# A change to a kernel

A Trainium2 kernel in raw Bass. Each change is traced through the code before it is run; then its result is given, and at the end why.

## The inputs

From the reference program:

~~~python
D_MODEL = 1024
BATCH = 1
SEQ = 256
DEPTH = 2
DEC_BATCH = 8
DEC_SEQ = 8
PAST_LEN = 256
PAGE_SIZE = 128
N_RET_LAYERS = DEPTH // 2
N_MOBA_LAYERS = DEPTH - N_RET_LAYERS
RET_HEADS = 4
RET_DK = D_MODEL // RET_HEADS
RET_DV = 2 * RET_DK
RET_VW = RET_HEADS * RET_DV
RET_CHUNK = 128
ROPE_BASE = 10000.0
MOBA_HEADS = 8
MOBA_HD = D_MODEL // MOBA_HEADS
MOBA_W = MOBA_HEADS * MOBA_HD
MOBA_BLOCK = 256
MOBA_TOPK = 3
MOBA_Q_BLOCK = 64
REL_BUCKETS = 32
REL_MAX_DIST = 128
EPS = 1e-6
kernel_name = "yoco_retention_moba_step"
_drawn_inputs = setup_inputs
def setup_inputs(seed: int = 0) -> dict:
    key = jax.random.key(seed)
    ks = jax.random.split(key, 20)
    n_pages = PAST_LEN // PAGE_SIZE
    n_used = DEC_BATCH * n_pages
    n_phys = n_used + n_used // 4
    def nrm(k, shape, scale):
        return jax.random.normal(k, shape, jnp.float32) * scale
    def gain(k, shape):
        return 1.0 + 0.02 * jax.random.normal(k, shape, jnp.float32)
    ret_in_w = 2 * RET_HEADS * RET_DK + 2 * RET_VW
    return {
        "x_prompt": nrm(ks[0], (BATCH, SEQ, D_MODEL), 1.0),
        "x_sample": nrm(ks[1], (DEC_BATCH, DEC_SEQ, D_MODEL), 1.0),
        "state_ret": nrm(ks[2], (N_RET_LAYERS, DEC_BATCH, RET_HEADS, RET_DK, RET_DV), RET_DK ** -0.5),
        "cache_k": nrm(ks[3], (n_phys, PAGE_SIZE, MOBA_HEADS, MOBA_HD), 1.0),
        "cache_v": nrm(ks[4], (n_phys, PAGE_SIZE, MOBA_HEADS, MOBA_HD), 1.0),
        "page_table": jax.random.permutation(ks[5], n_phys)[:n_used].reshape(DEC_BATCH, n_pages).astype(jnp.int32),
        "ret_norm_w": gain(ks[6], (N_RET_LAYERS, D_MODEL)),
        "ret_w_in": nrm(ks[7], (N_RET_LAYERS, D_MODEL, ret_in_w), D_MODEL ** -0.5),
        "ret_gn_w": gain(ks[8], (N_RET_LAYERS, RET_HEADS, RET_DV)),
        "ret_w_out": nrm(ks[9], (N_RET_LAYERS, RET_VW, D_MODEL), RET_VW ** -0.5),
        "kv_norm_w": gain(ks[10], (D_MODEL,)),
        "w_kv": nrm(ks[11], (D_MODEL, 2 * MOBA_W), D_MODEL ** -0.5),
        "k_norm_w": gain(ks[12], (MOBA_HD,)),
        "moba_norm_w": gain(ks[13], (N_MOBA_LAYERS, D_MODEL)),
        "moba_w_in": nrm(ks[14], (N_MOBA_LAYERS, D_MODEL, 2 * MOBA_W), D_MODEL ** -0.5),
        "q_norm_w": gain(ks[15], (N_MOBA_LAYERS, MOBA_HD)),
        "moba_w_out": nrm(ks[16], (N_MOBA_LAYERS, MOBA_W, D_MODEL), MOBA_W ** -0.5),
        "rel_bias": nrm(ks[17], (REL_BUCKETS, MOBA_HEADS), 0.5),
    }
def setup_inputs(seed=0):
    import zlib
    import numpy as np
    out = dict(_drawn_inputs(seed))
    spreads = {}
    factors = {'ret_gn_w': 5.472,
     'kv_norm_w': 2.907,
     'k_norm_w': 3.073,
     'moba_norm_w': 8.0,
     'q_norm_w': 8.0}
    for name, (base, spread) in spreads.items():
        noise = np.random.default_rng([zlib.crc32(name.encode()), seed]).standard_normal(out[name].shape)
        drawn = base * np.exp(spread * noise) if base else spread * noise
        out[name] = __import__('jax').numpy.asarray(drawn.astype(out[name].dtype))
    for name, factor in factors.items():
        out[name] = (out[name] * factor).astype(out[name].dtype)
    return out
~~~

## The kernel

This version passes the check below. Parts that the changes do not touch are left out, as marked.

~~~python
import math
from contextlib import ExitStack
import numpy as np
import concourse.bass as bass
from concourse import mybir
F32 = mybir.dt.float32
F32R = mybir.dt.float32r
I32 = mybir.dt.int32
ALU = mybir.AluOpType
ACT = mybir.ActivationFunctionType
AX = mybir.AxisListType
P = 128
D = 1024
KT = D // P
TP, TS = 256, 64
T = TP + TS
NSEQ, NEW = 8, 8
RH, DK, DV = 4, 256, 512
MH, HD = 8, 128
PAST, PAGE = 256, 128
NPG = PAST // PAGE
EPS = 1e-6
MASKED = -1e30
BUCKETS, MAX_DIST = 32, 128
CW = 2048
RAW = 3
NST = 8
NCP = 4
FAR = PAST + NEW - 1
LINE = 392
TOK = [(0, P), (P, P), (TP, TS)]
PAIRED = ("rv", "mk", "mv", "mo")
TILES = {"rq": 2, "rk": 2, "rv": 3, "rg": 2, "ro": 2, "mq": 2, "mk": 3, "mv": 3, "mg": 2, "mo": 3}
LOG_DECAY = [math.log1p(-(2.0 ** (-5 - h))) for h in range(RH)]
C_COS, C_SIN = 0, T
C_DS = 2 * T
C_QD = C_DS + RH * TS
C_KDP = C_QD + RH * TS
C_KDS = C_KDP + 2 * RH
C_SB = C_KDS + RH
C_DT = C_SB
C_N = C_DT + RH * TP
def shape_constants():
    half = DK // 2
    inv = np.float32(10000.0) ** (-np.arange(half, dtype=np.float32) / half)
    pos = np.concatenate([np.arange(TP), PAST + np.tile(np.arange(NEW), NSEQ)]).astype(np.float32)
# ... lines 47 to 64 left out
    eye = np.concatenate([np.eye(P), np.ones((P, P)), np.where(own, 0, MASKED)], axis=1)
# ... lines 66 to 73 left out
def kp_banks(n):
    return (6, 7) if n % 2 else (3, 4)
def sb_bank(pair):
    return (6, 3, 5, 5)[pair]
def tile_order(kind, a, b):
    return (2, 0, 1) if (kind, a, b) == ("mo", 1, 1) else tuple(range(TILES[kind]))
def make_schedule():
    chunks, steps, use, used = [], [], {}, [0] * 8
    def fill(bank, *key):
        use[(*key, bank)] = used[bank]
        used[bank] += 1
# ... lines 85 to 89 left out
        paired, n = kind in PAIRED, TILES[kind]
# ... lines 91 to 141 left out
    def states(h):
        return [[], [("XC", h, 0), ("UP", h, 0)], [("UP", h, 1)], [("XC", h, 1), ("UP", h, 2)], [("UP", h, 3)], [],
                [("FX", h), ("GNA", h), ("SG", h)], [("US", h)], [("SS", h)], [("SR", h), ("SM", h)]]
    for kt in range(KT):
# ... lines 146 to 156 left out
    def halves(g):
        return [(g[2 * n], g[2 * n + 1]) for n in range(len(g) // 2)]
# ... lines 159 to 176 left out
    for kt in range(KT + 1):
# ... lines 178 to 214 left out
        for lag, kind in ((4, "A"), (7, "B"), (9, "C")):
# ... lines 216 to 229 left out
def build(nc, a):
    chunks, steps, use = make_schedule()
    nchunks = len(chunks)
    ctx = ExitStack()
    with ctx:
        def sb(name, shape, dt=F32, stack=ctx):
            return stack.enter_context(nc.sbuf_tensor(name, shape, dt))
        def sem(name):
            return ctx.enter_context(nc.semaphore(name))
        w_raw = sb("w_raw", [P, RAW, CW])
        w_hi = sb("w_hi", [P, 2, CW], F32R)
        w_lo = sb("w_lo", [P, 2, CW], F32R)
        xT = sb("xT", [P, KT, T])
# ... lines 243 to 250 left out
        eye = sb("eye", [P, 2 * P + 4])
        ident, ones, own = eye[:, 0:P], eye[:, P:2 * P], eye[:, 2 * P:2 * P + 4]
        wcols = sb("wcols", [P, 48])
# ... lines 254 to 257 left out
        W_RET, W_KV, W_MOBA, W_GN, W_Q = 0, 8, 16, 24, 40
        ret = ExitStack()
        def rb(name, shape, dt=F32):
            return sb(name, shape, dt, ret)
# ... lines 262 to 298 left out
        wrow = spare[0:41, 0:P]
# ... lines 300 to 305 left out
        def mb(name, shape, dt=F32):
            return sb(name, shape, dt, moba)
# ... lines 308 to 337 left out
        bank = [ctx.enter_context(nc.psum_tensor(f"bank{i}", [P, 512], F32)) for i in range(8)]
        v_rows = nc.dram_tensor("v_rows", (NSEQ, 4, NEW, DV), F32, kind="Internal").ap()
        k_rows = nc.dram_tensor("k_rows", (NSEQ, 4, NEW, DK), F32, kind="Internal").ap()
        one_line = nc.dram_tensor("bias_line", (MH, LINE), F32, kind="Internal").ap()
        scratch = nc.dram_tensor("bias_lines", (P, MH, LINE), F32, kind="Internal").ap()
        x_loaded = [sem(f"x_loaded{t}") for t in range(3)]
        eye_loaded, wrow_loaded, cst_loaded = sem("eye_loaded"), sem("wrow_loaded"), sem("cst_loaded")
        roots_done, diag_done, wcols_done = sem("roots_done"), sem("diag_done"), sem("wcols_done")
        first_w_loaded, second_w_loaded, silu_done = sem("first_w_loaded"), sem("second_w_loaded"), sem("silu_done")
        w_loaded = [sem(f"w_loaded{i}") for i in range(RAW)]
        w_hi_done, w_lo_done, first_lo_done = sem("w_hi_done"), sem("w_lo_done"), sem("first_lo_done")
        bank_full = [sem(f"bank_full{i}") for i in range(8)]
        bank_read = [sem(f"bank_read{i}") for i in range(8)]
        eps_done = sem("eps_done")
        vp_hi_done, vp_lo_done, kd_hi_done, kd_lo_done = sem("vp_hi_done"), sem("vp_lo_done"), sem("kd_hi_done"), sem("kd_lo_done")
        sq_done, sq_sum_done, pair_sum_done = sem("sq_done"), sem("sq_sum_done"), sem("pair_sum_done")
        unsplit_done = sem("unsplit_done")
        x_hi_done, x_lo_done = sem("x_hi_done"), sem("x_lo_done")
        rot_done = sem("rot_done")
        vs_hi_done, vs_lo_done = sem("vs_hi_done"), sem("vs_lo_done")
        ks_hi_done, ks_lo_done = sem("ks_hi_done"), sem("ks_lo_done")
        v_rows_stored, k_rows_stored = sem("v_rows_stored"), sem("k_rows_stored")
        vq_loaded, kq_loaded = sem("vq_loaded"), sem("kq_loaded")
        dt_loaded = sem("dt_loaded")
        qz_done = sem("qz_done")
        gated_done = sem("gated_done")
        y_done, y_hi_done, y_lo_done = sem("y_done"), sem("y_hi_done"), sem("y_lo_done")
        fin_stored = sem("fin_stored")
# ... lines 366 to 385 left out
        class Steps:
            def __init__(self, eng, s):
                self.eng, self.s, self.n = eng, s, 0
            def __call__(self, ins):
                ins.then_inc(self.s, 1)
                self.n += 1
            def wait(self):
                self.eng.wait_ge(self.s, self.n)
        def await_free(pe, b, *key):
            if use[(*key, b)]:
                pe.wait_ge(bank_read[b], use[(*key, b)])
        def await_full(eng, b, *key):
            eng.wait_ge(bank_full[b], use[(*key, b)] + 1)
        def await_read(eng, b, *key):
            eng.wait_ge(bank_read[b], use[(*key, b)] + 1)
        def await_lo(eng, c, n):
            if c == 0 and n >= 2:
                eng.wait_ge(first_lo_done, n - 1)
            else:
                eng.wait_ge(w_lo_done, 4 * c + n + 1 - (2 if c else 0))
        def await_ks(eng, n):
            if n < 0:
                return
            if n % 8 == 7:
                await_full(eng, 5, "PS", n // 8)
            else:
                eng.wait_ge(ks_done, n + 1 - (n + 1) // 8)
        def window(n, bb):
            return wide[:, n, 24 * bb:24 * bb + 32]
        def x_pieces(c):
            return KT // 2 if chunks[c][0] in PAIRED else KT
        hi_parts = [s for s in steps if s[0] in ("YA", "PG")]
        lo_parts = [s for s in steps if s[0] in ("YB", "PG")]
        def y_hi(*step):
            return 3 * KT + hi_parts.index(step) + 1
        def y_lo(*step):
            return 3 * KT + lo_parts.index(step) + 1
        def await_ret_over(eng):
            for s in range(RH * NSEQ - NST, RH * NSEQ):
                eng.wait_ge(st_stored[s % NST], 16 * (s // NST + 1))
            eng.wait_ge(fin_stored, 16 * RH)
            eng.wait_ge(y_lo_done, RH)
        def qz_at(d):
            flat = qz[:, 256 * d:256 * d + 272].rearrange("p (g x) -> p g x", x=136)
            return flat[:, :, 0:P].rearrange("p g (j m) -> p g j m", m=32)[:, :, :, 0:NEW]
        def y_now(h):
            return raw_qk.ap().rearrange("p a e t -> p (a e) t") if h == 2 else scr[:, 0:4, :]
        def y_parts(h):
            k0 = 4 * (h % 2)
            hi, lo = (ym_hi, ym_lo) if h < 2 else (xn_hi, xn_lo)
            return hi[:, k0:k0 + 4, 0:T], lo[:, k0:k0 + 4, :]
        def up_bank(b, d):
            return (6, 7, 3, 4)[2 * (b % 2) + d]
        def tile_use(kind, i):
            c = [k for k, x in enumerate(chunks) if x[0] == kind and (kind not in PAIRED or x[2])][i // TILES[kind]]
            return next((s[3], *s[:3]) for s in steps if s[:3] == ("TILE", c, i % TILES[kind]))
        def await_chunk_used(eng, c):
            if chunks[c][0] in PAIRED and chunks[c][2] == 0:
                eng.wait_ge(pair_half, sum(x[0] in PAIRED and x[2] == 0 for x in chunks[0:c + 1]))
            else:
                await_full(eng, *next((s[3], *s[:3]) for s in steps if s[:3] == ("TILE", c, TILES[chunks[c][0]] - 1)))
        def chunk_source(c):
            kind, h, i = chunks[c]
            if kind in PAIRED:
                src, off = {"rv": (a["ret_w_in"][0], 2 * RH * DK), "mk": (a["w_kv"], 0), "mv": (a["w_kv"], D),
                            "mo": (a["moba_w_out"][0], 0)}[kind]
                return src.rearrange("(k p) n -> p k n", p=P)[:, KT // 2 * i:KT // 2 * i + KT // 2, off + 512 * h:off + 512 * h + 512]
            if kind[0] == "r" and kind != "ro":
                col = {"rq": h * DK, "rk": RH * DK + h * DK,
                       "rg": 2 * RH * DK + RH * DV + h * DV + i * 256}[kind]
                return a["ret_w_in"][0].rearrange("(k p) n -> p k n", p=P)[:, :, col:col + 256]
            if kind == "ro":
                return a["ret_w_out"][0].rearrange("(k p) n -> p k n", p=P)[:, KT * h:KT * h + KT, 256 * i:256 * i + 256]
            src, off = {"mq": (a["moba_w_in"][0], 0), "mg": (a["moba_w_in"][0], D)}[kind]
            return src.rearrange("(k p) n -> p k n", p=P)[:, :, off + 256 * h:off + 256 * h + 256]
        def chunk_view(buf, c, s):
            return buf[:, s, :].rearrange("p (k n) -> p k n", k=x_pieces(c))
# ... lines 463 to 465 left out
        def out_rows(name):
            p, s = a[f"{name}_prompt"], a[f"{name}_sample"]
            if name != "y":
                p, s = p.rearrange("b t h d -> b t (h d)"), s.rearrange("b t h d -> b t (h d)")
            return [p[0, 0:P], p[0, P:TP], s.rearrange("b t d -> (b t) d")]
# ... lines 471 to 473 left out
        def _(sp):
            n_stored = [0]
            skew = MH * LINE - 1
            def store(dst, src):
                sp.dma_start(dst, src).then_inc(stored, 16)
                n_stored[0] += 16
            def load_chunk(c):
                if c >= nchunks:
                    return
                if c >= RAW:
                    await_lo(sp, c - RAW, 1)
                    await_lo(sp, c - RAW, 3)
                to, src = chunk_view(w_raw, c, c % RAW), chunk_source(c)
                if c == 0:
                    sp.dma_start(to[:, 0:2], src[:, 0:2]).then_inc(first_w_loaded, 16)
                    sp.dma_start(to[:, 2:4], src[:, 2:4]).then_inc(second_w_loaded, 16)
                    to, src = to[:, KT // 2:KT], src[:, KT // 2:KT]
                sp.dma_start(to, src).then_inc(w_loaded[c % RAW], 16)
            def load_state(s):
                if s >= RH * NSEQ:
                    return
                if s >= NST:
                    sp.wait_ge(st_stored[s % NST], 16 * (s // NST))
                elif s < 3:
                    await_full(sp, KT - 1, "X", KT - 1)
                    sp.wait_ge(roots_done, 2)
                sp.dma_start(st[:, s % NST, :].rearrange("p (k e) -> p k e", k=2),
                             st_dram[s % NSEQ, s // NSEQ]).then_inc(st_loaded[s % NST], 16)
            def store_state(s):
                for d in range(2):
                    await_read(sp, up_bank(s, d), "UP", s // NSEQ, s % NSEQ // 2)
                sp.dma_start(st_out[s % NSEQ, s // NSEQ],
                             st[:, s % NST, :].rearrange("p (k e) -> p k e", k=2)).then_inc(st_stored[s % NST], 16)
            def load_pair(pair):
                load_state(2 * pair)
                load_state(2 * pair + 1)
            def store_pair(pair):
                store_state(2 * pair)
                store_state(2 * pair + 1)
            def load_page(n):
                m, vals = n % 16, n >= 16
                if n >= 16 + NCP:
                    sp.wait_ge(pv_done, n - 15 - NCP)
                elif n >= NCP:
                    await_full(sp, kp_banks(n - NCP)[1], "KP", n - NCP)
                page = sp.value_load(pages[0:1, m:m + 1], min_val=0, max_val=a["cache_k"].shape[0] - 1)
                src = a["cache_v"] if vals else a["cache_k"]
                sp.dma_start(cache[:, n % NCP, :], src[bass.ds(page, 1)].rearrange("o p h d -> p (o h d)"))\
                    .then_inc(cache_loaded[n % NCP], 16)
            for t, (c0, m) in enumerate(TOK):
                sp.dma_start(st[0:m, t, :], x_rows[t]).then_inc(x_loaded[t], 16)
                if t == 0:
                    sp.dma_start(eye[:, :], a["c_eye"]).then_inc(eye_loaded, 16)
            sp.wait_ge(wrow_loaded, 16 * 5)
            load_chunk(0)
            load_chunk(1)
            sp.dma_start(cst[:, :], a["c_ret"][:, 0:C_SB]).then_inc(cst_loaded, 16)
            sp.dma_start(dt[:, :], a["c_ret"][:, C_DT:C_DT + TP]).then_inc(dt_loaded, 16)
            sp.dma_start(hot[:, :], a["c_hot"]).then_inc(table_loaded, 16)
            sp.dma_start(relb[:, :], a["rel_bias"]).then_inc(table_loaded, 16)
            for step in steps:
                kind = step[0]
                if kind == "CHUNK":
                    c = step[1]
                    load_chunk(c + 2)
                    if c == 3:
# ... lines 540 to 621 left out
                elif kind == "KX" and step[1] % 2 == 0:
                    p = step[1] // 2
                    for t, (c0, m) in enumerate(TOK):
                        await_read(sp, *tile_use("mk", 3 * p + t))
                        sp.dma_start(k_out[t][:, 512 * p:512 * p + 512], rows[0:m, t, :]).then_inc(rows_stored, 16)
                elif kind == "SN":
# ... lines 628 to 645 left out
        def _(pe):
            def close(mm, b):
                mm.then_inc(bank_full[b], 1)
            def project(step):
# ... lines 650 to 655 left out
                if c == 0:
                    if i == 1:
                        return
                    tiles = [(0, b), (1, tile_use("rq", 1)[0])]
                    await_free(pe, *tile_use("rq", 1))
                if base + k0 == 0:
                    await_free(pe, b, "TILE", whole, i)
                hi, lo = chunk_view(w_hi, c, c % 2), chunk_view(w_lo, c, c % 2)
                x_hi, x_lo = xn_hi[:, :, 0:T], xn_lo
                if kind in ("mq", "mg") or (kind, h) == ("ro", 0):
                    x_hi, x_lo = ym_hi, ym_lo
                first = {"rq": 8, "mq": 16, "mk": 24}.get(kind) if h == 0 and i == 0 else None
                stacked = paired and i == 2
                if stacked and h == 0 and k0 == 0:
                    pe.wait_ge(stack_done, {"rv": 1, "mk": 2, "mv": 2, "mo": 3 + part}[kind])
                for wk in range(k0, k1):
                    k = base + wk
                    if i == tile_order(*chunks[c])[0] and paired:
                        await_lo(pe, c, wk)
                    elif i == 0 and not paired and k % 2 == 0:
                        await_lo(pe, c, k // 2)
                    if kind == "ro" and part == 0 and i == 0 and k % 4 == 0:
                        pe.wait_ge(y_lo_done, 2 * h + k // 4 + 1)
                    if stacked:
                        for n, w in enumerate((hi, lo)):
                            mm = pe.matmul(bank[b][:, :], xn_hi[:, k, TP:T + TS], w[:, wk, :],
                                           start=k == 0 and n == 0, stop=k == KT - 1 and n == 1)
                        continue
                    if first:
                        pe.wait_ge(x_lo_done, first - 8 + k + 1)
                    if kind == "mo" and h == 0 and i == 0:
                        pe.wait_ge(x_lo_done, y_lo("YB", k))
                    for n, (w, x) in enumerate(((hi, x_hi), (hi, x_lo), (lo, x_hi))):
                        flags = {"start": k == 0 and n == 0, "stop": k == KT - 1 and n == 2 and kind != "mo"}
                        if paired:
                            c0, m = TOK[i]
                            mm = pe.matmul(bank[b][0:m, :], x[:, k, c0:c0 + m], w[:, wk, :], **flags)
                            continue
                        for tile, out in tiles:
                            mm = pe.matmul(bank[out][:, 0:T], w[:, wk, P * tile:P * tile + P], x[:, k, :], **flags)
                            if flags["stop"]:
                                close(mm, out)
                if not paired:
                    return
# ... lines 700 to 709 left out
            for step in steps:
                kind = step[0]
                if kind == "X":
                    pe.wait_ge(eps_done, 1)
                    for n in range(5):
                        pe.matmul(bank[7][:, 0:TP], qz[:, 0:P], qz[:, 0:TP], start=True, stop=True)
                    pe.wait_ge(eye_loaded, 16)
                    for t, (c0, m) in enumerate(TOK):
                        pe.wait_ge(x_loaded[t], 16)
                        for kt in range(KT):
                            mm = pe.transpose(bank[kt][:, c0:c0 + m], st[0:m, t, P * kt:P * kt + P], ident[0:m, 0:m])
                            if t == 2 and kt == 3:
                                pe.wait_ge(wrow_loaded, 16 * 5)
                                mm = pe.transpose(bank[3][:, 384:425], wrow[:, :], ident[0:41, 0:41])
                            if t == 2 and kt < KT - 1:
                                close(mm, kt)
                    for n in range(7):
                        mm = pe.matmul(bank[7][:, 384:512], qz[:, 0:P], qz[:, 0:P], start=True, stop=True)
                    close(mm, 7)
                elif kind == "RP":
                    pe.wait_ge(diag_done, 1)
                    await_free(pe, 3, *step)
                    for t, (c0, m) in enumerate(TOK):
                        mm = pe.matmul(bank[3][:, c0:c0 + m], ones[0:m, :], diag[0:m, t, 0:m], start=True, stop=True)
                    close(mm, 3)
                elif kind == "NS":
                    kt = step[1]
                    if kt == 1:
                        await_free(pe, 5, "NORM", 1)
                    if kt < KT - 2:
                        pe.wait_ge(pair_sum_done, kt // 2 + 1)
# ... lines 741 to 879 left out
                elif kind == "KX":
                    c = step[1]
                    for t in range(3):
                        await_read(pe, *tile_use("mk", 3 * (c // 2) + t))
                    def key_columns(i, t):
                        c0, m = TOK[t]
                        at = 256 * (c % 2) + P * i
                        return pe.transpose(bank[6 + i][:, c0:c0 + m], rows[0:m, t, at:at + P], ident[0:m, 0:m])
# ... lines 888 to 966 left out
        def _(act):
            done = Steps(act, act_steps)
            def lower_half(dst, b):
                act.activation(dst, bank[b][TS:P, :], ACT.Copy).then_inc(half_done, 1)
            def split_hi(c, n):
                if c >= nchunks:
                    return
                if c == 0 and n < 2:
                    act.wait_ge((first_w_loaded, second_w_loaded)[n], 16)
                elif n == (2 if c == 0 else 0):
                    act.wait_ge(w_loaded[c % RAW], 16 * (c // RAW + 1))
                    if c >= 2:
                        await_chunk_used(act, c - 2)
                part = slice(CW // 4 * n, CW // 4 * (n + 1))
                act.activation(w_hi[:, c % 2, part], w_raw[:, c % RAW, part], ACT.Copy).then_inc(w_hi_done, 1)
            for r0, name, n in ((W_RET, "ret_norm_w", 8), (W_KV, "kv_norm_w", 8), (W_MOBA, "moba_norm_w", 8),
                                (W_GN, "ret_gn_w", 16), (W_Q, "q_norm_w", 1)):
                v = a[name]
                v = {1: lambda: v, 2: lambda: v.rearrange("a n -> (a n)"),
                     3: lambda: v.rearrange("a h n -> (a h n)")}[len(v.shape)]()
                act.dma_start(wrow[r0:r0 + n, :], v.rearrange("(r p) -> r p", p=P)).then_inc(wrow_loaded, 16)
            act.wait_ge(eps_done, 1)
            nk = 0
            for step in steps:
# ... lines 991 to 996 left out
                elif kind == "W":
# ... lines 998 to 1001 left out
                    act.activation(ym_hi[:, kt, :], xT[:, kt, :], ACT.Copy, scale=wcols[:, W_MOBA + kt:W_MOBA + kt + 1])\
                        .then_inc(x_hi_done, 1)
                elif kind == "SQ":
                    kt = step[1]
                    await_read(act, *tile_use("ro", KT + kt))
                    if kt == 0:
                        act.wait_ge(y_lo_done, RH)
                    act.activation(scr[:, kt, :], xT[:, kt, :], ACT.Square).then_inc(sq_done, 1)
                elif kind == "RMS":
                    await_full(act, 5, "NORM", 1)
                    act.activation(rsb[:, :], bank[5][:, 0:T], ACT.Sqrt, bias=eps[:, 0:1], scale=1.0 / D)\
                        .then_inc(bank_read[5], 1)
                elif kind == "NB":
# ... lines 1015 to 1019 left out
                    act.wait_ge(unsplit_done, kt + 1)
                    act.activation(xn_hi[:, kt, 0:T], scr[:, kt, :], ACT.Copy).then_inc(x_hi_done, 1)
                elif kind == "ST":
                    n = step[1]
                    act.wait_ge(x_lo_done, (8, 24, y_lo("PG", 0), y_lo("PG", 1))[n])
                    if n:
                        await_full(act, *tile_use(*(("rv", 11), ("mv", 5), ("mv", 5))[n - 1]))
# ... lines 1027 to 1039 left out
                elif kind == "ME":
                    head = step[1]
                    await_read(act, *tile_use("mq", head))
                    if head >= 2:
                        act.wait_ge(qs_done, head - 1)
# ... lines 1045 to 1050 left out
                                   scale=wcols[:, W_Q:W_Q + 1])
                    act.activation(mqT[:, head, :], ps[:, head % 2, :], ACT.Copy, scale=wcols[:, W_Q:W_Q + 1])\
                        .then_inc(q_done, 1)
                elif kind == "X":
                    done(act.activation(rms[:, 3:4], eps[:, 0:1], ACT.Sqrt))
                    flat = scr.ap().rearrange("p k t -> p (k t)")
                    for t in range(2):
                        act.wait_ge(x_loaded[t], 16)
                        done(act.activation(flat[:, D * t:D * t + D], st[:, t, :], ACT.Square, accum_out=rms[:, t:t + 1]))
                elif kind == "NORM":
                    def scaled(kt):
                        if kt < 2:
                            await_read(act, kt, "X", kt)
                        else:
                            await_full(act, kt, "X", kt)
                        src = xT[:, kt, :] if kt < 2 else bank[kt][:, 0:T]
                        act.activation(xn_hi[:, kt, 0:T], src, ACT.Copy,
                                       scale=wcols[:, W_RET + kt:W_RET + kt + 1]).then_inc(x_hi_done, 1)
                    def keep(kt):
                        act.wait_ge(x_lo_done, kt + 1)
                        act.activation(xT[:, kt, :], bank[kt][:, 0:T], ACT.Copy).then_inc(bank_read[kt], 1)
                    await_full(act, 3, "X", 3)
                    act.activation(wcols[:, 0:41], bank[3][:, 384:425], ACT.Copy).then_inc(wcols_done, 1)
                    act.wait_ge(wcols_done, 1)
                    scaled(0)
                    split_hi(0, 0)
                    scaled(1)
                    scaled(2)
                    split_hi(0, 1)
                    scaled(3)
                    split_hi(0, 2)
                    scaled(4)
                    scaled(5)
                    keep(3)
                    split_hi(0, 3)
                    scaled(6)
                    scaled(7)
                    keep(2)
                elif kind == "TILE":
                    c, i, b = step[1:]
                    what, h, part = chunks[c]
                    if what in ("rq", "ro") and i == 1 and (what == "ro" or h) and part == 0 and (what == "rq" or h == 0):
                        last = h - 1 if what == "rq" else RH - 1
                        await_read(act, *tile_use("rg", 4 * last + 3))
                        act.activation(gs[:, 2:4, :], gs[:, 2:4, :], ACT.Silu).then_inc(silu_done, 1)
                    if what in ("ro", "mq"):
                        continue
                    if what == "mo" and i == 1:
# ... lines 1099 to 1182 left out
                elif kind == "OP":
                    h = step[1]
                    if h == 0:
                        act.wait_ge(x_lo_done, KT)
                    elif h < RH - 1:
                        act.wait_ge(y_lo_done, h)
# ... lines 1189 to 1267 left out
                elif kind == "YA":
# ... lines 1269 to 1271 left out
                    act.wait_ge(yf_done, h + 1)
                    act.activation(xn_hi[:, h, 0:TP], yf[:, h % 2, :], ACT.Copy).then_inc(x_hi_done, 1)
                elif kind == "PG":
                    hs = slice(4 * step[1], 4 * step[1] + 4)
                    act.wait_ge(yfs_done, step[1] + 1)
                    await_full(act, *tile_use("mv", 5))
                    act.activation(xn_hi[:, hs, TP:T], yfs[:, hs, :], ACT.Copy).then_inc(x_hi_done, 1)
        @block.vector
        def _(dve):
            done = Steps(dve, dve_steps)
            def split_lo(c, n):
                if c >= nchunks:
                    return
                part = slice(CW // 4 * n, CW // 4 * (n + 1))
                dve.wait_ge(w_hi_done, 4 * c + n + 1)
                dve.tensor_tensor(w_lo[:, c % 2, part], w_raw[:, c % RAW, part], w_hi[:, c % 2, part].bitcast(F32),
                                  ALU.subtract).then_inc(w_lo_done, 1)
            def normed(kt, col, src):
                dve.scalar_tensor_tensor(scr[:, kt, :], src, wcols[:, col + kt:col + kt + 1], rsb[:, :],
                                         ALU.mult, ALU.mult).then_inc(unsplit_done, 1)
            def lower(kt):
                dve.wait_ge(x_hi_done, kt + 1)
                dve.tensor_tensor(xn_lo[:, kt, :], scr[:, kt, :], xn_hi[:, kt, 0:T].bitcast(F32), ALU.subtract)\
                    .then_inc(x_lo_done, 1)
            n_half = [0]
            def upper_half(dst, b):
                n_half[0] += 1
                dve.wait_ge(half_done, n_half[0])
                return dve.tensor_tensor(dst, bank[b][0:TS, :], dst, ALU.add)
            def own_values_lo(h):
                dve.wait_ge(vs_hi_done, h + 1)
                dve.scalar_tensor_tensor(vs_lo[:, :], vs[:, :], rms[0:TS, 2:3], vs_hi[:, :].bitcast(F32), ALU.mult, ALU.subtract)\
                    .then_inc(vs_lo_done, 1)
            nk = 0
            for step in steps:
                kind = step[0]
                if kind == "WS":
                    split_lo(*step[1:])
                elif kind == "NORM":
                    def scaled_lo(kt):
                        dve.wait_ge(x_hi_done, kt + 1)
                        src = xT[:, kt, :] if kt < 2 else bank[kt][:, 0:T]
                        dve.scalar_tensor_tensor(xn_lo[:, kt, :], src, wcols[:, W_RET + kt:W_RET + kt + 1],
                                                 xn_hi[:, kt, 0:T].bitcast(F32), ALU.mult, ALU.subtract).then_inc(x_lo_done, 1)
                    for kt in range(2):
                        await_full(dve, kt, "X", kt)
                        dve.tensor_copy(xT[:, kt, :], bank[kt][:, 0:T]).then_inc(bank_read[kt], 1)
                    for kt in range(2):
                        await_read(dve, kt, "X", kt)
                    dve.wait_ge(wcols_done, 1)
                    scaled_lo(0)
                    split_lo(0, 0)
                    scaled_lo(1)
                    scaled_lo(2)
                    split_lo(0, 1)
                    for kt in range(3, KT):
                        scaled_lo(kt)
                elif kind == "ST" and step[1] == 0:
                    dve.wait_ge(roots_done, 2)
                    done(dve.reciprocal(rms[:, 0:2], rms[:, 0:2]))
                    done(dve.reciprocal(rms[0:TS, 2:3], rms[0:TS, 2:3]))
                    done.wait()
                    dve.wait_ge(eye_loaded, 16)
                    for t, (c0, m) in enumerate(TOK):
                        ins = dve.tensor_scalar(diag[0:m, t, 0:m], ident[0:m, 0:m], rms[0:m, t:t + 1], None, ALU.mult)
                    ins.then_inc(diag_done, 1)
                elif kind == "RP":
# ... lines 1339 to 1341 left out
                    for i in range(2):
                        b = tile_use("rq", i)[0]
                        await_full(dve, *tile_use("rq", i))
                        dve.tensor_tensor(raw_qk[:, 0, i, :], bank[b][:, 0:T], rin[:, :], ALU.mult).then_inc(bank_read[b], 1)
                elif kind == "W":
                    kt = step[1]
                    dve.wait_ge(x_hi_done, KT + kt + 1)
                    dve.scalar_tensor_tensor(ym_lo[:, kt, :], xT[:, kt, :], wcols[:, W_MOBA + kt:W_MOBA + kt + 1],
                                             ym_hi[:, kt, :].bitcast(F32), ALU.mult, ALU.subtract).then_inc(x_lo_done, 1)
                elif kind == "RMS":
                    await_read(dve, 5, "NORM", 1)
                    done(dve.reciprocal(rsb[:, :], rsb[:, :]))
                    done.wait()
                elif kind == "NB":
# ... lines 1356 to 1358 left out
                    if kt:
                        dve.wait_ge(x_hi_done, 2 * KT + kt)
                        dve.tensor_tensor(xn_lo[:, kt - 1, :], scr[:, kt - 1, :], xn_hi[:, kt - 1, 0:T].bitcast(F32),
                                          ALU.subtract).then_inc(x_lo_done, 1)
                elif kind == "ME":
                    head = step[1]
                    b = tile_use("mq", head)[0]
                    await_full(dve, *tile_use("mq", head))
                    if head >= 2:
                        dve.wait_ge(q_done, head - 1)
                    dve.tensor_tensor(ps[:, head % 2, :], bank[b][:, 0:T], rsb[:, :], ALU.mult).then_inc(bank_read[b], 1)
                elif kind == "TILE":
                    c, i, b = step[1:]
                    what, h, part = chunks[c]
                    if what == "ro":
                        n = 2 * part + i
                        await_full(dve, b, *step[:3])
                        if h:
                            await_read(dve, *tile_use("ro", n))
                        dve.tensor_tensor(xT[:, n, :], xT[:, n, :], bank[b][:, 0:T], ALU.add).then_inc(bank_read[b], 1)
                    elif what in ("rq", "rk"):
                        qk = int(what == "rk")
# ... lines 1381 to 1386 left out
                    elif what == "rg":
# ... lines 1388 to 1390 left out
                        else:
                            dve.wait_ge(gated_done, h)
                        dve.tensor_tensor(gs[:, 2 * part + i, :], bank[b][:, 0:T], rin[:, :], ALU.mult).then_inc(bank_read[b], 1)
                    elif what == "rv" and i == 2:
                        upper_half(vs[:, :], b).then_inc(bank_read[b], 1)
# ... lines 1396 to 1403 left out
                    elif what == "mk":
# ... lines 1405 to 1412 left out
                        if nk >= 2:
                            await_read(dve, *tile_use("mk", nk - 2))
                        dve.tensor_reduce(kss[0:m, nk % 2, :], key_sq[0:m, :].rearrange("p (h d) -> p h d", d=HD), AX.X, ALU.add)\
                            .then_inc(key_sum_done, 1)
# ... lines 1417 to 1453 left out
                elif kind == "OP":
                    h = step[1]
                    dve.wait_ge(kd_hi_done, h + 1)
                    dve.tensor_tensor(kd_lo[:, :, :], kd[:, :, :], kd_hi.bitcast(F32), ALU.subtract).then_inc(kd_lo_done, 1)
                    dve.wait_ge(vp_hi_done, h + 1)
                    await_full(dve, 7, *step)
                    for t in range(2):
                        dve.tensor_tensor(vp_lo[:, t, :], vp[:, t, :], vp_hi[:, t, :].bitcast(F32), ALU.subtract).then_inc(vp_lo_done, 1)
                elif kind == "UP":
                    h, pair = step[1:]
# ... lines 1464 to 1561 left out
                elif kind == "SD":
# ... lines 1563 to 1565 left out
                    done.wait()
                    dve.tensor_scalar(ps[:, p % 2, :], ps[:, p % 2, :], dens[:, p:p + 1], None, ALU.mult).then_inc(sa_done, 1)
                elif kind == "A":
                    h = step[1]
# ... lines 1570 to 1596 left out
                elif kind == "YB":
                    h = step[1]
                    dve.wait_ge(x_hi_done, y_hi("YA", h))
                    dve.tensor_tensor(xn_lo[:, h, 0:TP], yf[:, h % 2, :], xn_hi[:, h, 0:TP].bitcast(F32), ALU.subtract)\
                        .then_inc(x_lo_done, 1)
                elif kind == "PG":
                    hs = slice(4 * step[1], 4 * step[1] + 4)
# ... lines 1604 to 1609 left out
                    ins.then_inc(yfs_done, 1)
                    dve.wait_ge(x_hi_done, y_hi(*step))
                    dve.tensor_tensor(xn_lo[:, hs, TP:T], yfs[:, hs, :], xn_hi[:, hs, TP:T].bitcast(F32), ALU.subtract)\
                        .then_inc(x_lo_done, 1)
        @block.gpsimd
        def _(pool):
            done = Steps(pool, pool_steps)
            done(pool.memset(eps[:, 0:1], EPS))
            done(pool.memset(qz[:, :], 0.0))
            done(pool.memset(s2[:, :], 0.0))
            done.wait()
            pool.memset(eps[:, 1:2], EPS * HD).then_inc(eps_done, 1)
            cos, sin = cst[:, C_COS:C_COS + T], cst[:, C_SIN:C_SIN + T]
            for n in range(2, 4):
                part = slice(CW // 4 * n, CW // 4 * (n + 1))
                pool.wait_ge(w_hi_done, n + 1)
                pool.tensor_tensor(w_lo[:, 0, part], w_raw[:, 0, part], w_hi[:, 0, part].bitcast(F32), ALU.subtract)\
                    .then_inc(first_lo_done, 1)
            for step in steps:
                kind = step[0]
                if kind == "TILE" and chunks[step[1]][0] in ("rq", "rk") and step[2] == 1:
                    c, i, b = step[1:]
                    what, h, _ = chunks[c]
                    qk = int(what == "rk")
                    if h == 0 and qk == 0:
                        pool.wait_ge(cst_loaded, 16)
                    for n in range(2):
# ... lines 1637 to 1653 left out
                elif kind == "KT":
                    pool.wait_ge(ks_hi_done, step[1] + 1)
                    pool.tensor_tensor(ks_lo[:, :], ks[:, :], ks_hi[:, :].bitcast(F32), ALU.subtract).then_inc(ks_lo_done, 1)
                    if step[1]:
                        await_full(pool, 5, "UR", step[1] - 1)
# ... lines 1659 to 1668 left out
                    await_ret_over(pool)
                    pool.memset(wide[:, :, :], 0.0).then_inc(wide_cleared, 1)
                    pool.wait_ge(wide_cleared, 1)
                    pool.memset(mvs[TS:P, :], 0.0)
                    pool.memset(ptn[TS:P, :, :], 0.0).then_inc(pads_cleared, 1)
                    pool.wait_ge(pads_cleared, 1)
                    done(pool.memset(bn[:, :, :], MASKED))
                elif kind == "ME" and step[1] == MH - 1:
                    pool.wait_ge(bias_loaded, 16 * MH)
                    pool.wait_ge(eye_loaded, 16)
                    done.wait()
                    for u in range(4):
                        at = TS // 2 * (u // 2)
                        ins = pool.tensor_tensor(bn[:, u, at:at + TS // 2].rearrange("p (b t) -> p b t", b=4),
                                                 bs[:, u % 2, PAST:PAST + NEW].rearrange("p (o t) -> p o t", o=1)
                                                 .broadcast_to((P, 4, NEW)),
                                                 own.rearrange("p (b o) -> p b o", o=1).broadcast_to((P, 4, NEW)), ALU.add)
                    ins.then_inc(bn_done, 1)
_OUTS = [("y_prompt", (1, TP, D)), ("y_sample", (NSEQ, NEW, D)),
# ... lines 1688 to 1690 left out
def kernel(**inputs):
# ... lines 1692 to 1697 left out
    for name, v in given.items():
        arrays[f"in_{name}"] = v
        aps[name] = nc.dram_tensor(f"in_{name}", v.shape, mybir.dt.from_np(v.dtype), kind="ExternalInput").ap()
    for name, shape in _OUTS:
        aps[name] = nc.dram_tensor(f"out_{name}", shape, F32, kind="ExternalOutput").ap()
# ... lines 1703 to 1706 left out
~~~

## The check

Each version is built for the chip and then run in the instruction-level simulator with its race detector on. The run must end, and the outputs must be finite and agree with the reference within bounds. A version can fail by a data race, a semaphore race, a deadlock, NaN or inf, wrong values, a read of memory that it has not written, or a refusal by the build. The simulator fills memory that was never written with NaN and refuses most reads of bytes that still belong to an earlier tile.

## Change 1, to the kernel above

~~~diff
--- before.py
+++ after.py
@@ -353,6 +353,7 @@
         sq_done, sq_sum_done, pair_sum_done = sem("sq_done"), sem("sq_sum_done"), sem("pair_sum_done")
         unsplit_done = sem("unsplit_done")
         x_hi_done, x_lo_done = sem("x_hi_done"), sem("x_lo_done")
+        x_turned, x_copied, wrow_turned, ones_loaded = sem("x_turned"), sem("x_copied"), sem("wrow_turned"), sem("ones_loaded")
         rot_done = sem("rot_done")
         vs_hi_done, vs_lo_done = sem("vs_hi_done"), sem("vs_lo_done")
         ks_hi_done, ks_lo_done = sem("ks_hi_done"), sem("ks_lo_done")
@@ -399,10 +400,10 @@
         def await_read(eng, b, *key):
             eng.wait_ge(bank_read[b], use[(*key, b)] + 1)
         def await_lo(eng, c, n):
-            if c == 0 and n >= 2:
-                eng.wait_ge(first_lo_done, n - 1)
+            if c == 0 and n == 3:
+                eng.wait_ge(first_lo_done, 1)
             else:
-                eng.wait_ge(w_lo_done, 4 * c + n + 1 - (2 if c else 0))
+                eng.wait_ge(w_lo_done, 4 * c + n + 1 - (1 if c else 0))
         def await_ks(eng, n):
             if n < 0:
                 return
@@ -523,10 +524,12 @@
             for t, (c0, m) in enumerate(TOK):
                 sp.dma_start(st[0:m, t, :], x_rows[t]).then_inc(x_loaded[t], 16)
                 if t == 0:
-                    sp.dma_start(eye[:, :], a["c_eye"]).then_inc(eye_loaded, 16)
+                    sp.dma_start(ident, a["c_eye"][:, 0:P]).then_inc(eye_loaded, 16)
             sp.wait_ge(wrow_loaded, 16 * 5)
             load_chunk(0)
+            sp.wait_ge(second_w_loaded, 16)
             load_chunk(1)
+            sp.dma_start(eye[:, P:2 * P + 4], a["c_eye"][:, P:2 * P + 4]).then_inc(ones_loaded, 16)
             sp.dma_start(cst[:, :], a["c_ret"][:, 0:C_SB]).then_inc(cst_loaded, 16)
             sp.dma_start(dt[:, :], a["c_ret"][:, C_DT:C_DT + TP]).then_inc(dt_loaded, 16)
             sp.dma_start(hot[:, :], a["c_hot"]).then_inc(table_loaded, 16)
@@ -664,13 +667,16 @@
                 x_hi, x_lo = xn_hi[:, :, 0:T], xn_lo
                 if kind in ("mq", "mg") or (kind, h) == ("ro", 0):
                     x_hi, x_lo = ym_hi, ym_lo
-                first = {"rq": 8, "mq": 16, "mk": 24}.get(kind) if h == 0 and i == 0 else None
+                first = {"mq": 16, "mk": 24}.get(kind) if h == 0 and i == 0 else None
                 stacked = paired and i == 2
                 if stacked and h == 0 and k0 == 0:
                     pe.wait_ge(stack_done, {"rv": 1, "mk": 2, "mv": 2, "mo": 3 + part}[kind])
                 for wk in range(k0, k1):
                     k = base + wk
-                    if i == tile_order(*chunks[c])[0] and paired:
+                    if c == 0:
+                        pe.wait_ge(w_hi_done, k // 2 + 1)
+                        pe.wait_ge(x_hi_done, k + 1)
+                    elif i == tile_order(*chunks[c])[0] and paired:
                         await_lo(pe, c, wk)
                     elif i == 0 and not paired and k % 2 == 0:
                         await_lo(pe, c, k // 2)
@@ -687,6 +693,10 @@
                         pe.wait_ge(x_lo_done, y_lo("YB", k))
                     for n, (w, x) in enumerate(((hi, x_hi), (hi, x_lo), (lo, x_hi))):
                         flags = {"start": k == 0 and n == 0, "stop": k == KT - 1 and n == 2 and kind != "mo"}
+                        if c == 0 and n == 1:
+                            pe.wait_ge(x_lo_done, k + 1)
+                        elif c == 0 and n == 2:
+                            await_lo(pe, c, k // 2)
                         if paired:
                             c0, m = TOK[i]
                             mm = pe.matmul(bank[b][0:m, :], x[:, k, c0:c0 + m], w[:, wk, :], **flags)
@@ -717,17 +727,24 @@
                     for t, (c0, m) in enumerate(TOK):
                         pe.wait_ge(x_loaded[t], 16)
                         for kt in range(KT):
+                            if t == 1 and kt == 3:
+                                pe.wait_ge(wcols_done, 1)
+                            if t == 2 and kt < 2:
+                                pe.wait_ge(x_copied, kt + 1)
                             mm = pe.transpose(bank[kt][:, c0:c0 + m], st[0:m, t, P * kt:P * kt + P], ident[0:m, 0:m])
-                            if t == 2 and kt == 3:
-                                pe.wait_ge(wrow_loaded, 16 * 5)
-                                mm = pe.transpose(bank[3][:, 384:425], wrow[:, :], ident[0:41, 0:41])
+                            if t == 1 and kt < 2:
+                                mm.then_inc(x_turned, 1)
                             if t == 2 and kt < KT - 1:
                                 close(mm, kt)
-                    for n in range(7):
+                        if t == 0:
+                            pe.wait_ge(wrow_loaded, 16 * 5)
+                            pe.transpose(bank[3][:, 384:425], wrow[:, :], ident[0:41, 0:41]).then_inc(wrow_turned, 1)
+                    for n in range(3):
                         mm = pe.matmul(bank[7][:, 384:512], qz[:, 0:P], qz[:, 0:P], start=True, stop=True)
                     close(mm, 7)
                 elif kind == "RP":
                     pe.wait_ge(diag_done, 1)
+                    pe.wait_ge(ones_loaded, 16)
                     await_free(pe, 3, *step)
                     for t, (c0, m) in enumerate(TOK):
                         mm = pe.matmul(bank[3][:, c0:c0 + m], ones[0:m, :], diag[0:m, t, 0:m], start=True, stop=True)
@@ -1057,9 +1074,13 @@
                     for t in range(2):
                         act.wait_ge(x_loaded[t], 16)
                         done(act.activation(flat[:, D * t:D * t + D], st[:, t, :], ACT.Square, accum_out=rms[:, t:t + 1]))
+                        if t == 0:
+                            act.wait_ge(wrow_turned, 1)
+                            act.activation(wcols[:, 0:41], bank[3][:, 384:425], ACT.Copy).then_inc(wcols_done, 1)
                 elif kind == "NORM":
                     def scaled(kt):
                         if kt < 2:
+                            act.wait_ge(x_copied, kt + 1)
                             await_read(act, kt, "X", kt)
                         else:
                             await_full(act, kt, "X", kt)
@@ -1069,8 +1090,6 @@
                     def keep(kt):
                         act.wait_ge(x_lo_done, kt + 1)
                         act.activation(xT[:, kt, :], bank[kt][:, 0:T], ACT.Copy).then_inc(bank_read[kt], 1)
-                    await_full(act, 3, "X", 3)
-                    act.activation(wcols[:, 0:41], bank[3][:, 384:425], ACT.Copy).then_inc(wcols_done, 1)
                     act.wait_ge(wcols_done, 1)
                     scaled(0)
                     split_hi(0, 0)
@@ -1078,14 +1097,14 @@
                     scaled(2)
                     split_hi(0, 1)
                     scaled(3)
+                    scaled(4)
                     split_hi(0, 2)
-                    scaled(4)
                     scaled(5)
-                    keep(3)
+                    scaled(6)
                     split_hi(0, 3)
-                    scaled(6)
                     scaled(7)
                     keep(2)
+                    keep(3)
                 elif kind == "TILE":
                     c, i, b = step[1:]
                     what, h, part = chunks[c]
@@ -1307,6 +1326,10 @@
                 kind = step[0]
                 if kind == "WS":
                     split_lo(*step[1:])
+                elif kind == "X":
+                    for kt in range(2):
+                        dve.wait_ge(x_turned, kt + 1)
+                        dve.tensor_copy(xT[:, kt, 0:TP], bank[kt][:, 0:TP]).then_inc(x_copied, 1)
                 elif kind == "NORM":
                     def scaled_lo(kt):
                         dve.wait_ge(x_hi_done, kt + 1)
@@ -1315,7 +1338,8 @@
                                                  xn_hi[:, kt, 0:T].bitcast(F32), ALU.mult, ALU.subtract).then_inc(x_lo_done, 1)
                     for kt in range(2):
                         await_full(dve, kt, "X", kt)
-                        dve.tensor_copy(xT[:, kt, :], bank[kt][:, 0:T]).then_inc(bank_read[kt], 1)
+                        dve.tensor_copy(xT[:, kt, TP:T], bank[kt][:, TP:T]).then_inc(bank_read[kt], 1)
+                    dve.wait_ge(x_copied, 2)
                     for kt in range(2):
                         await_read(dve, kt, "X", kt)
                     dve.wait_ge(wcols_done, 1)
@@ -1324,7 +1348,10 @@
                     scaled_lo(1)
                     scaled_lo(2)
                     split_lo(0, 1)
-                    for kt in range(3, KT):
+                    scaled_lo(3)
+                    scaled_lo(4)
+                    split_lo(0, 2)
+                    for kt in range(5, KT):
                         scaled_lo(kt)
                 elif kind == "ST" and step[1] == 0:
                     dve.wait_ge(roots_done, 2)
@@ -1620,11 +1647,10 @@
             done.wait()
             pool.memset(eps[:, 1:2], EPS * HD).then_inc(eps_done, 1)
             cos, sin = cst[:, C_COS:C_COS + T], cst[:, C_SIN:C_SIN + T]
-            for n in range(2, 4):
-                part = slice(CW // 4 * n, CW // 4 * (n + 1))
-                pool.wait_ge(w_hi_done, n + 1)
-                pool.tensor_tensor(w_lo[:, 0, part], w_raw[:, 0, part], w_hi[:, 0, part].bitcast(F32), ALU.subtract)\
-                    .then_inc(first_lo_done, 1)
+            part = slice(3 * CW // 4, CW)
+            pool.wait_ge(w_hi_done, 4)
+            pool.tensor_tensor(w_lo[:, 0, part], w_raw[:, 0, part], w_hi[:, 0, part].bitcast(F32), ALU.subtract)\
+                .then_inc(first_lo_done, 1)
             for step in steps:
                 kind = step[0]
                 if kind == "TILE" and chunks[step[1]][0] in ("rq", "rk") and step[2] == 1:
@@ -1675,7 +1701,7 @@
                     done(pool.memset(bn[:, :, :], MASKED))
                 elif kind == "ME" and step[1] == MH - 1:
                     pool.wait_ge(bias_loaded, 16 * MH)
-                    pool.wait_ge(eye_loaded, 16)
+                    pool.wait_ge(ones_loaded, 16)
                     done.wait()
                     for u in range(4):
                         at = TS // 2 * (u // 2)
~~~

### Trace

1. Hunks, in order.
   - Four semaphores are added: `x_turned`, `x_copied`, `wrow_turned`, `ones_loaded`.
   - `await_lo` now maps chunk 0 part 3 to `first_lo_done` 1 and everything else to `w_lo_done`, with offset 1 instead of 2.
   - The SP queue loads `ident` alone under `eye_loaded`. It waits `second_w_loaded` before chunk 1, and loads `ones`/`own` under `ones_loaded`.
   - `project` gives chunk 0 separate waits for w_hi, x_hi, x_lo and w_lo.
   - PE step X: the `wrow` transpose into bank 3 moves after t=0. Banks 0 and 1 get `x_turned`/`x_copied` handshakes, and there are three filler matmuls instead of seven. RP waits `ones_loaded`.
   - ACT: the `wcols` copy moves into X, `scaled` gains a wait, and the order of `split_hi`, `scaled` and `keep` changes.
   - DVE: a new X branch copies columns 0:256 of banks 0 and 1. NORM copies 256:320 and takes over `split_lo(0, 2)`.
   - GpSimd keeps only part 3 of chunk 0. Its bias step waits `ones_loaded`.

2. The eye split. `eye` is 260 columns: `ident` 0:128, `ones` 128:256, `own` 256:260. The two DMAs cover 0:128 and 128:260. The transposes and `diag` use `ident`, after `eye_loaded` 16. RP reads `ones` after `pe.wait_ge(ones_loaded, 16)`, which orders later PE reads too. GpSimd reads `own` after its own wait on the same value. The printed readers are therefore all covered.

3. Banks 0 and 1. At t=1, kt=0 the transpose raises `x_turned` to 1, and kt=1 raises it to 2. DVE copies bank 0 on 1 and bank 1 on 2. PE meanwhile writes other banks, and before t=2 it waits `x_copied` 1 for bank 0 and 2 for bank 1. Can the DVE read collide with a PE write to the same bank? No: `pe.wait_ge(x_copied, kt + 1)` stands before each t=2 write. NORM then copies 256:320 after `await_full`. The readers of `xT` wait both `x_copied` and `bank_read`, so both halves are written.

4. Bank 3. After t=0, PE waits `wrow_loaded` 80 and transposes into columns 384:425. ACT waits `wrow_turned`, copies, and raises `wcols_done`. PE waits that before t=1, kt=3, so ACT's read and the next PE write to bank 3 are ordered. Is there a cycle? ACT reaches the copy after `x_loaded[0]` and one Square, and neither needs PE's t=1 work. The five wrow DMAs were issued by ACT before its steps, so the chain ends.

5. ACT and DVE in NORM. ACT runs scaled 0, hi 0, scaled 1, 2, hi 1, scaled 3, 4, hi 2, scaled 5, 6, hi 3, scaled 7, keep 2, keep 3. DVE runs lo 0, split 0, lo 1, 2, split 1, lo 3, 4, split 2, lo 5 to 7. Each DVE wait names an earlier ACT increment. `keep(2)` and `keep(3)` need `x_lo_done` 3 and 4, which need only `x_hi_done` up to 4. The order does not block itself.

6. PE on chunk 0. Each part is 512 columns, two k values of 256. For k=0 it waits w_hi 1, x_hi 1, x_lo 1, then `w_lo_done` 1. For k=4 these are 3, 5, 5 and `w_lo_done` 3. For k=7 they are 4, 8, 8 and `first_lo_done` 1. Every operand has its writer's count. The offset agrees as well: chunk 0 now gives three `w_lo_done` increments, so chunk 1 part 0 is value 4, and 4+0+1-1=4.

7. The other user of `await_lo` is SP's `load_chunk`: `await_lo(sp, c - RAW, 1)` and `await_lo(sp, c - RAW, 3)`. For c=4 these become `w_lo_done` 5 and 7. Value 7 is the last part of chunk 1, so the pair suffices. For c=3 they become `await_lo(sp, 0, 1)`, which is `w_lo_done` 2, and `await_lo(sp, 0, 3)`, which is `first_lo_done` 1. Formerly the second asked for `first_lo_done` 2 and so covered both GpSimd parts, 2 and 3. Now part 2 belongs to DVE and is the third `w_lo_done` increment. Neither wait asks for it.

8. Does another chain order part 2? The DMA for chunk 3 writes all of `w_raw[:, 0, :]`, 2048 columns. DVE's `split_lo(0, 2)` reads `w_raw[:, 0, 1024:1536]`.
   - `w_lo_done` 2 is raised by `split_lo(0, 1)`, which precedes lo 3, lo 4 and split 2 on DVE.
   - `first_lo_done` 1 comes from GpSimd after `w_hi_done` 4, an ACT increment. By then ACT has waited only for DVE's early bank copies, and nothing of `split_lo(0, 2)`.
   - ACT's own read of part 2 is covered, since `w_hi_done` reaches 4 only after it.

   As the Trainium skill's overview of the architecture says, the engines run in parallel and synchronise only through semaphores. DVE's read therefore has no edge to the DMA.

9. Could SP be held by something earlier? Chunk 3 is requested at step `CHUNK` 1 by `load_chunk(c + 2)`. Before it SP waits `wrow_loaded` and `second_w_loaded`, and chunk 2 has no `await_lo` because c<RAW. The `roots_done` wait in `load_state` could bring a later DVE point with it, but the printed branch shows more work only under `if c == 3`, after this load. Handlers in the omitted SP lines, and the step order from `make_schedule`, are not shown, so they cannot be counted as a closing wait.

10. Timing may leave the numbers right: GpSimd's part 3 starts after `w_hi_done` 4, while DVE's split 2 may start at 3. That is likelihood, not order; DVE still has lo 3 and lo 4 ahead of split 2. The remaining hunks (filler matmuls into bank 7, the extra SP wait for `second_w_loaded`) touch no unordered bytes.

11. Forecast: the reload of raw-weight slot 0 by chunk 3 is unordered against DVE's read of chunk 0 part 2, because `await_lo(sp, 0, 3)` no longer implies part 2. No deadlock or missing value was found ahead of it. The likely first failure is a data race on `w_raw`, with the omitted SP lines as the main doubt.

Verdict before the run: it fails with a data race (chance of passing: 13 in 100).

### Result

The version failed with a data race.

~~~text
RaceCondition: Single-core race (core 0)
WRITE(w_raw) without proper synchronization with prior op READ(w_raw) which is DVE instruction #12, but this WRITE is only synchronized with DVE instructions through #9. The current op is SDMA packets on HWDGE queue of SP (qSPDynamicHW) engines 0,1,2,3,4,5,6,7,8,9,10,11,12,13,14,15 (#14 on engine 0).
Prior Instruction I-5810 : DVE TensorTensor wait:S[w_hi_done]>=3 out=[dt.float32r@w_lo_set+1024:[[4096, 128], [1, 512]]] in=[dt.float32@w_raw_set+1024:[[6144, 128], [1, 512]], dt.float32@w_hi_set+1024:[[4096, 128], [1, 512]]] op=AluOpType.subtract  update:S[w_lo_done]++1
Current Instruction I-70 :  SP DMACopy wait:S[first_lo_done]>=1 out=[dt.float32@w_raw_set:[[6144, 128], [512, 4], [1, 512]]] in=[dt.float32@in_ret_w_in_set+3147776:[[6144, 128], [786432, 4], [1, 512]]] queue=qSPDynamicHW mode=Copy oob_is_err=True cce_op=AluOpType.bypass single_packet=False ant_dge_precooked=True  update:S[w_loaded0]+=16
~~~

## Trying a fix

Steps 7 and 8 found this. DVE instruction #12 is `split_lo(0, 2)`, reading `w_raw` from 1024. SP's chunk 3 DMA orders DVE only through #9, `split_lo(0, 1)`; `first_lo_done` 1 covers only part 3. The reload must also wait for `w_lo_done` 3.

~~~diff
--- before.py
+++ after.py
@@ -483,5 +483,5 @@
                     return
                 if c >= RAW:
-                    await_lo(sp, c - RAW, 1)
+                    await_lo(sp, c - RAW, 2)
                     await_lo(sp, c - RAW, 3)
                 to, src = chunk_view(w_raw, c, c % RAW), chunk_source(c)
~~~

For chunk 3 the waits become `w_lo_done` 3 and `first_lo_done` 1, covering DVE through #12 and GpSimd's part 3. Later chunks wait for parts 2 and 3, and DVE still raises both counts in order. DVE reaches `split_lo(0, 2)` without needing chunk 3, so the later count should close no cycle. The main doubt is a second fault hidden behind this early race, perhaps in a left-out user of the altered counts. Chance of passing: 88 in 100.

The patched version passed the check.

The run confirms that waiting for part 2 of chunk 0 removes the reported race and that no second fault lay behind it in the simulator; the patched version was not run on a chip. The patch cures the fault. It gives up the overlap of chunk 3's reload with `split_lo(0, 2)`, which was the race itself, and with lo 3 and lo 4, which stand before it on DVE. For later chunks the wait for part 3 already implied part 2, so no order is added. The doubt about left-out users did not come true. No hunk was tested alone.

## Why change 1 failed

The deciding rule is in the Trainium skill's architecture overview: engines run in parallel, and unsynchronised access to the same memory is a real hazard. A DMA may reload a buffer only after a wait or an explicit drain that covers the last compute read of it on every engine. Before the change, `first_lo_done` 2 gave that cover for parts 2 and 3, since it needed both GpSimd parts, and `w_lo_done` 2 gave it for parts 0 and 1.

A chip could be harmed: the DMA could replace the raw weights before DVE subtracts, giving a wrong `w_lo`. GpSimd's later start may often hide it; not run.

The trace in hindsight. The forecast was right, by the real cause; steps 7 and 8 decided it.

Step 5 is loose in "which need only `x_hi_done` up to 4": on DVE, lo 3 queues behind `split_lo(0, 1)`, so `x_lo_done` 4 also needs `w_hi_done` 2. ACT raises that before both keeps, so the conclusion survives.

Step 9 left open the left-out SP lines and the unseen schedule; the message settles that no wait there reached the racing read. Step 10's remark on timing was not tested.

To carry over. When a piece of work moves to another engine and its semaphore, recount every wait that stood for the whole set, above all the one that frees the source buffer for a DMA, since its highest-numbered part may no longer imply the moved one.
